# A change to a kernel

A Trainium2 kernel in raw Bass. Each change is traced through the code before it is run; then its result is given, and at the end why.

## The inputs

From the reference program:

~~~python
D_MODEL = 2048
BATCH = 1
SEQ = 256
DEPTH = 1
DEC_BATCH = 8
DEC_SEQ = 1
PAST_LEN = 2048
PAGE_SIZE = 128
A_HEADS = 4
A_DK = 128
A_DV = 128
A_WIDTH = A_HEADS * A_DV
B_HEADS = 8
B_DK = 128
B_DV = 128
B_WIDTH = B_HEADS * B_DV
C_BLOCKS = 8
C_WIDTH = 512
C_BLOCK = C_WIDTH // C_BLOCKS
RG_C = 8.0
CONV_W = 4
MIX_WIDTH = A_WIDTH + B_WIDTH + C_WIDTH
D_FF = -(-8 * D_MODEL // (3 * 256)) * 256
CHUNK = 64
NORM_EPS = 1e-6
L2_EPS = 1e-6
IN_SIZES = (A_HEADS * A_DK, A_HEADS * A_DK, A_WIDTH, A_WIDTH,
            B_HEADS * B_DK, B_HEADS * B_DK, B_WIDTH, B_WIDTH,
            B_HEADS, B_HEADS,
            C_WIDTH, C_WIDTH)
IN_TOTAL = sum(IN_SIZES)
kernel_name = "hybrid_hgrn2_gdn_rglru_decode_step"
~~~

The reference program's inputs, by name, type and shape:

~~~text
x_prompt: float32 [1, 256, 2048]
x_sample: float32 [8, 1, 2048]
state_hgrn: float32 [1, 8, 4, 128, 128]
state_gdn: float32 [1, 8, 8, 128, 128]
state_gdn_conv: float32 [1, 8, 3, 3072]
state_rglru_h: float32 [1, 8, 512]
state_rglru_conv: float32 [1, 8, 3, 512]
ln_mix_pre: float32 [1, 2048]
ln_mix_post: float32 [1, 2048]
ln_ffn_pre: float32 [1, 2048]
ln_ffn_post: float32 [1, 2048]
w_in: float32 [1, 2048, 7184]
w_out: float32 [1, 2048, 2048]
a_lb_logits: float32 [1, 512]
a_norm: float32 [1, 128]
b_conv_w: float32 [1, 4, 3072]
b_A_log: float32 [1, 8]
b_dt_bias: float32 [1, 8]
b_norm: float32 [1, 128]
c_conv_w: float32 [1, 4, 512]
c_conv_b: float32 [1, 512]
c_wa: float32 [1, 8, 64, 64]
c_ba: float32 [1, 512]
c_wx: float32 [1, 8, 64, 64]
c_bx: float32 [1, 512]
c_lam: float32 [1, 512]
w_gate: float32 [1, 2048, 5632]
w_up: float32 [1, 2048, 5632]
w_down: float32 [1, 5632, 2048]
~~~

## The kernel

This version passes the check below. Parts that the changes do not touch are left out, as marked.

~~~python
from contextlib import ExitStack
from math import log
import concourse.bass as bass
from concourse import mybir
F32 = mybir.dt.float32
F32R = mybir.dt.float32r
ALU = mybir.AluOpType
ACT = mybir.ActivationFunctionType
AX = mybir.AxisListType
ds = bass.ds
P = 128
L = 256
NB = 8
T = L + NB
# ... lines 15 to 17 left out
FT = FF // P
# ... lines 19 to 21 left out
RING = 4
AHEAD = RING - 1
# ... lines 24 to 26 left out
LEVELS = 7
CONVW = 4
XW = 3 + L + NB * CONVW
# ... lines 30 to 41 left out
B_CONV, C_BIAS, C_BA, C_BX, C_LAM, A_NORM, B_NORM, C_HIST = 112, 208, 212, 216, 220, 224, 225, 226
# ... lines 43 to 47 left out
def hybrid_layer(nc, x_prompt, x_sample, state_hgrn, state_gdn, state_gdn_conv, state_rglru_h, state_rglru_conv,
# ... lines 49 to 53 left out
    with ExitStack() as ctx:
# ... lines 55 to 74 left out
        masks = put("masks", [P, 1 + LEVELS, P])
# ... lines 76 to 88 left out
        convw = put("convw", [P, 2, 2, CONVW])
# ... lines 90 to 95 left out
        pair = put("pair", [P, 6, 4])
        spair = put("spair", [P, 2, 16])
        small = put("small", [P, 6, 16])
        S = put("S", [P, 2, 2, P])
# ... lines 100 to 102 left out
        oT = put("oT", [P, 2, T])
# ... lines 104 to 112 left out
        TT = put("TT", [P, 4, P])
        u = put("u", [P, 4, P])
        Ss = put("Ss", [P, 16, P])
# ... lines 116 to 119 left out
        TM = rsv[:, 512:1024].rearrange("p (x t) -> p x t", x=4)
        lev = put("lev", [P, LEVELS, 512], offset=place["decay"])
        prod = sqv[:, 0:1024].rearrange("p (l t) -> p l t", l=8)
        attT = TT
        qA = u[:, :, :].rearrange("p (j c) t -> p j (c t)", j=2)
        q_s = small[:, 2, :]
        v_s = small[:, 4, :]
# ... lines 127 to 154 left out
        after = overlay + 2 * FT * T * 4
        sqo = put("sqo", [P, 2, 2, T], offset=after)
        sacc = put("sacc", [P, 2, T], offset=after + 32 * T)
        sgate = put("sgate", [P, 2, T], offset=after + 16 * T)
        hidF = put("hidF", [P, 2, T], offset=after + 24 * T)
        ffg = put("ffg", [P, KT, T], offset=place["act_lo"])
        ytok = put("ytok", [P, 3, D], offset=overlay)
        ps = ctx.enter_context(nc.psum_tensor("ps", [P, 8, 512], F32))
        def acc(par):
            return ps[:, 2 * par:2 * par + 2, 0:T]
        def quad(bank):
            return ps[:, bank, :].rearrange("p (x t) -> p x t", x=4)
# ... lines 167 to 172 left out
        raw_q = sem("raw_q")
        hist_in = sem("hist_in")
        conv_done = sem("conv_done")
        silu_done = sem("silu_done")
# ... lines 177 to 191 left out
        mx = {n: sem("mx_" + n) for n in (
            "pair",
# ... lines 194 to 205 left out
            "tm",
# ... lines 207 to 218 left out
            "s1c",
# ... lines 220 to 224 left out
            "ks",
# ... lines 226 to 228 left out
            "sdec",
            "ub",
            "sn",
            "os",
# ... lines 233 to 239 left out
            "ld",
            "st",
        )}
        a_ = {n: sem("ha_" + n) for n in (
# ... lines 244 to 251 left out
            "fs",
# ... lines 253 to 255 left out
            "tm",
            "at",
            "pr",
            "rd",
            "vs",
# ... lines 261 to 282 left out
        def _(sp):
# ... lines 284 to 288 left out
            def load(c, slot, src, first=False):
                if not first:
                    sp.wait_ge(lo_done, c - RING + 1)
                sp.dma_start(raw[:, slot], src).then_inc(raw_in[slot], 16)
# ... lines 293 to 317 left out
            sp.dma_start(bcA[:, :], b_A_log.broadcast_to([P, 8])).then_inc(bc_in, 16)
            sp.dma_start(bcD[:, :], b_dt_bias.broadcast_to([P, 8])).then_inc(bc_in, 16)
# ... lines 320 to 351 left out
        def _(pool):
# ... lines 353 to 364 left out
            const(pool.affine_select(out=ident, in_=ident, compare_op=ALU.not_equal, fill=1.0, base=0,
                                     pattern=[[-1, P]], channel_multiplier=1))
            const(pool.affine_select(out=upper[:, :], in_=upper[:, :], compare_op=ALU.is_ge, fill=0.0, base=0,
                                     pattern=[[1, P]], channel_multiplier=-1))
            assert steps[0] == 8
            for l in range(1, LEVELS + 1):
# ... lines 371 to 374 left out
                const(pool.affine_select(out=v, in_=v, compare_op=ALU.is_ge, fill=0.0, base=0,
                                         pattern=[[-2 * m, P // (2 * m)], [0, 2 * m]], channel_multiplier=1))
                const(pool.affine_select(out=v, in_=v, compare_op=ALU.is_ge, fill=0.0, base=m - 1,
# ... lines 378 to 381 left out
            def history(n, slot, tile0, is_c=False):
# ... lines 383 to 387 left out
                for t in range(2):
                    dst = xraw[:, slot, t, 3 + L:XW].rearrange("p (b j) -> p b j", j=CONVW)
                    src = hv[:, :, :, ds(tile0 + t, 1)].rearrange("p b j o -> p b (j o)")
                    pool.tensor_copy(dst[:, :, 0:3], src).then_inc(hist_in, 1)
                    pool.tensor_copy(convw[:, slot, t, :], wv[:, :, ds(tile0 + t, 1)].rearrange("p j o -> p (j o)"))\
# ... lines 393 to 395 left out
            def states(n, k, src):
# ... lines 397 to 399 left out
                for j in range(2):
                    pool.dma_start(Ss[:, 8 * j:8 * j + 8, :],
                                   src[0, :, ds(2 * k + j, 1)].rearrange("b o d e -> d (b o) e")).then_inc(mx["ld"], 16)
            def store(n, k, dst_s, dst_p):
# ... lines 404 to 406 left out
                for j in range(2):
                    pool.dma_start(dst_s[0, :, ds(2 * k + j, 1)].rearrange("b o d e -> d (b o) e"),
                                   Ss[:, 8 * j:8 * j + 8, :]).then_inc(mx["st"], 16)
                    pool.dma_start(dst_p[0, 0, ds(2 * k + j, 1)].rearrange("o d e -> d (o e)"),
                                   S[:, j, 1, :]).then_inc(mx["st"], 16)
            def b_mixer(n, between=None):
                states(n, n, state_gdn)
# ... lines 414 to 424 stand in the diff
                        between()
                    if l == 2:
                        pool.wait_ge(mx["tt"], n + 1)
                    else:
                        pool.wait_ge(mx["x"], 6 * n + l - 2)
                    pool.tensor_tensor(AL, AT[:, :, :], masks[:, l, :].unsqueeze(1).broadcast_to([P, 4, P]),
                                       ALU.mult).then_inc(mx["al"], 1)
                store(n, n, o_gdn_s, o_gdn_p)
            def a_mixer(n, k):
# ... lines 434 to 443 stand in the diff
                pool.tensor_tensor(two(kend_f), two(kend_f), nrm[:, 0, :, 0:L], ALU.mult).then_inc(a_["wp"], 1)
                pool.wait_ge(a_["q"], 3 * k + 3)
                pool.tensor_tensor(nwT[:, :, :], nwT[:, :, :], qA[:, :, P:L], ALU.mult).then_inc(a_["wp"], 1)
                store(n, k, o_hgrn_s, o_hgrn_p)
            const(pool.memset(wbd[:, :, :, :], 0.0))
            for w, src in enumerate((c_wa, c_wx)):
                for h in range(2):
# ... lines 451 to 469 left out
            pool.tensor_tensor(rs[:, :, :], rs[:, :, :], qkv[:, 0:2].rearrange("p a j t -> p (a j) t"), ALU.mult)\
# ... lines 471 to 482 left out
            def residual_pool(n, src, dst, base):
                pool.wait_ge(o_r, 2 * n + 2)
                pool.wait_ge(drained[1], base)
                s = slice(12, 16)
                pool.tensor_tensor(src[:, s], src[:, s], rbc[:, :].unsqueeze(1).broadcast_to([P, 4, T]), ALU.mult)\
# ... lines 488 to 496 left out
        def _(pe):
            def chunk(c, slot, par, k0, nk, x_hi, x_lo, half=None, begin=0):
                if half != 1:
                    pe.wait_ge(lo_done, c + 1)
                for m in range(2):
                    if half is not None and m != half:
                        continue
                    for k in range(CK):
                        out = ps[:, 2 * par + m, 0:T]
                        wh, wl = w_hi[:, slot, k, m * P:m * P + P], w_lo[:, slot, k, m * P:m * P + P]
# ... lines 507 to 568 left out
            def b_step(hp, n):
# ... lines 570 to 576 left out
                if hp == 3:
                    pe.wait_ge(mx["ln"], n + 1)
                    pe.wait_ge(mx["pair"], 2 * n + 2)
                    for x in range(4):
                        pe.matmul(ps[:, 4, x * P:x * P + P], pair[:, F_G, x:x + 1].broadcast_to([P, P]), upper[:, :],
                                  start=True, stop=True)
                    for x in range(4):
                        pe.matmul(ps[:, 5, x * P:x * P + P], pair[:, F_BETA, x:x + 1].broadcast_to([P, P]), ident,
                                  start=True, stop=True)
                    for x in range(4):
                        last = pe.transpose(ps[:, 7, x * P:x * P + P],
                                            qkv[:, 2, x // 2, (x % 2) * P:(x % 2) * P + P], ident)
                    last.then_inc(mx["bc"], 1)
                if hp == 5:
                    pe.wait_ge(mx["nrm"], 2 * n + 2)
                    for x in range(4):
# ... lines 593 to 606 stand in the diff
                    for x in range(4):
                        kn = nrm[:, 1, x // 2, (x % 2) * P:(x % 2) * P + P]
                        pe.matmul(ps[:, 4, x * P:x * P + P], kn, kb[:, x, :], start=True, stop=True)
# ... lines 610 to 616 stand in the diff
                    l = 2 + (hp - 12) // 2
                    if hp % 2 == 0:
                        pe.wait_ge(mx["al"], 6 * n + l - 1)
                        pe.wait_ge(mx["t"], 12 * n + 2 * l - 3)
                        for x in range(4):
                            last = pe.matmul(ps[:, 4, x * P:x * P + P], AL[:, x, :], TM[:, x, :], start=True, stop=True)
                        last.then_inc(mx["x"], 1)
                    else:
                        pe.wait_ge(mx["xc"], 6 * n + l - 1)
                        for x in range(4):
                            last = pe.matmul(ps[:, 5, x * P:x * P + P], XM[:, x, :], TT[:, x, :], start=True, stop=True)
                        if l == LEVELS - 1:
                            for x in range(4):
# ... lines 630 to 637 stand in the diff
                    for x in range(4):
                        last = pe.matmul(ps[:, 7, x * P:x * P + P],
                                         small[:, 3, 4 * i + x:4 * i + x + 1].broadcast_to([P, P]), ident,
                                         start=True, stop=True)
                    last.then_inc(mx["ub"], 1)
                if hp == 24:
                    pe.wait_ge(mx["t"], 12 * n + 12)
                    for j in range(2):
                        pe.matmul(ps[:, 4, j * P:j * P + P], TT[:, 2 * j, :], vb[:, 2 * j, :], start=True, stop=True)
                    for j in range(2):
                        last = pe.matmul(ps[:, 5, j * P:j * P + P], kbe[:, 2 * j + 1, :], TT[:, 2 * j + 1, :],
# ... lines 649 to 656 left out
                if hp == 26:
                    pe.wait_ge(mx["s1c"], n + 1)
                    for j in range(2):
                        o = ps[:, 4, 256 + j * P:256 + j * P + P]
                        pe.matmul(o, TT[:, 2 * j + 1, :], vb[:, 2 * j + 1, :], start=True, stop=False)
# ... lines 662 to 682 left out
            def a_step(hp, n, k):
# ... lines 684 to 692 left out
                if hp in (10, 12, 14, 16):
# ... lines 694 to 696 left out
                    else:
                        pe.wait_ge(a_["tm"], 2 * k + 2)
                    for x in range(4):
                        y = 4 * i + x
                        last = pe.matmul(ps[:, 7, x * P:x * P + P],
                                         v_s[:, y:y + 1].broadcast_to([P, P]), ident,
                                         start=True, stop=True)
                    last.then_inc(mx["ub"], 1)
                if hp in (16, 18, 20, 22):
# ... lines 706 to 709 left out
                    if x == 1:
                        pe.wait_ge(mx["sn"], 16 * n + 16)
                    if x >= 2:
                        pe.wait_ge(a_["pr"], 8 * k + 2 * x - 2)
                    t = slice((x % 2) * P, (x % 2) * P + P)
                    pe.matmul(ps[:, b0, 0:P], nrm[:, 0, x // 2, t], qA[:, x // 2, t], start=True, stop=True)
                    for l in range(1, LEVELS + 1):
# ... lines 717 to 728 stand in the diff
                    last.then_inc(mx["s1"], 1)
                if hp == 26:
                    pe.wait_ge(mx["s1c"], n + 1)
                    pe.wait_ge(a_["rd"], 4 * k + 4)
                    pe.wait_ge(a_["wp"], 2 * k + 2)
                    for j in range(2):
                        pe.matmul(ps[:, 5, 256 + j * P:256 + j * P + P], ke_tm[:, 2 * j + 1, :], v_tm[:, 2 * j + 1, :],
# ... lines 736 to 744 left out
            def round_(r, mixer):
                for pos in range(SLOTS):
# ... lines 747 to 749 left out
                    for half in range(2):
                        chunk(SLOTS * r + pos, pos % 4, q % 2, 4 * (pos % 4), KT, act_hi, act_lo, half)
                        mixer(2 * pos + half)
# ... lines 753 to 788 left out
            for s, (g, i) in enumerate(OUT_START):
# ... lines 790 to 796 left out
                if s == 0:
                    pe.wait_ge(wbd_in, 64)
                    pe.wait_ge(silu_done, 28)
# ... lines 800 to 854 left out
        def _(act):
            def A(out, in_, f=ACT.Copy, **kw):
                return act.activation(out, in_, f, **kw)
            def split(turn, slot, first=False):
                act.wait_ge(raw_in[slot], 16 * turn + 16)
                if not first:
                    act.wait_ge(pe_used, RING * turn + slot - RING + 1)
                A(w_hi[:, slot], raw[:, slot]).then_inc(hi_done, 1)
# ... lines 863 to 865 left out
            for i, (t, n) in enumerate(((2, NB), (0, P), (1, P))):
# ... lines 867 to 871 left out
                A(xss[0:n, 1, t:t + 1], xss[0:n, 0, t:t + 1], ACT.Ln, scale=1.0 / D, bias=eps[0:n]).then_inc(x_ss, 1)
                act.wait_ge(x_ss, 3 * i + 2)
                A(xss[0:n, 1, t:t + 1], xss[0:n, 1, t:t + 1], ACT.Exp, scale=-0.5).then_inc(x_ss, 1)
            act.wait_ge(gain_in, 1)
            for q in range(4):
                if q < AHEAD:
                    split(0, q, first=True)
                for k in range(4 * q, 4 * q + 4):
                    act.wait_ge(xn_pe, k + 1)
                    A(act_hi[:, k], ps[:, 2 + k % 4, 0:T], scale=params[:, G_MIX_PRE + k:G_MIX_PRE + k + 1])\
# ... lines 882 to 884 left out
            def rms():
                ln_exp_tables()
                act.wait_ge(nz_pe, 1)
                A(rbc[:, :], ps[:, 5, 0:T], ACT.Ln, scale=1.0 / D, bias=eps).then_inc(nz_r, 1)
                act.wait_ge(nz_r, 1)
                A(rbc[:, :], rbc[:, :], ACT.Exp, scale=-0.5).then_inc(nz_r, 1)
            def gating():
# ... lines 892 to 894 left out
                A(zz[:, 1, :], zz[:, 1, :], ACT.Exp, scale=-1.0).then_inc(st_act, 1)
# ... lines 896 to 915 left out
            def evac_conv(g, par, n, slot, tail, tile0):
                acc_ready(g)
                act.wait_ge(hist_in, 4 * n + 4)
                A(xraw[:, slot, :, 3:3 + L], acc(par)[:, :, 0:L]).then_inc(raw_q, 1)
                new = xraw[:, slot, :, 3 + L:XW].rearrange("p t (b j) -> p t b j", j=CONVW)[:, :, :, 3]
                A(new, acc(par)[:, :, L:T]).then_inc(raw_q, 1)
                A(tail[:, 0:11, ds(tile0, 2)], acc(par)[:, :, L - 3:T].rearrange("p t k -> p k t"))\
                    .then_inc(drained[par], 1)
            def silu_conv(n, which, f=ACT.Silu):
                act.wait_ge(conv_done, n + 1)
                A(qkv[:, which, :, 0:L], conv[:, :, 0:L], f).then_inc(silu_done, 1)
                A(qkv[:, which, :, L:T], conv[:, :, L + 3:CW:CONVW], f).then_inc(silu_done, 1)
# ... lines 928 to 933 stand in the diff
                    act.wait_ge(silu_done, 6 * n + 6)
                    if not first:
                        act.wait_ge(mx["oss"], n)
                    A(sq[:, :, :], qkv[:, 0:2].rearrange("p a j t -> p (a j) t"), ACT.Square).then_inc(mx["sq"], 1)
                if pos == 1:
                    ln_exp_tables()
                    act.wait_ge(mx["ss"], n + 1)
                    if not first:
                        act.wait_ge(mx["og"], 2 * n)
                    A(rs[:, :, :], ps[:, 4:8, 0:T], ACT.Ln, bias=eps).then_inc(mx["ln"], 1)
                    act.wait_ge(mx["ln"], n + 1)
                    A(rs[:, :, :], rs[:, :, :], ACT.Exp, scale=-0.5).then_inc(mx["rs"], 1)
                if pos == 2:
                    act.wait_ge(mx["d"], 2 * n + 1)
                    A(eb[:, :, :], quad(4), ACT.Exp).then_inc(mx["eb"], 1)
                if pos == 3:
                    act.wait_ge(mx["d"], 2 * n + 2)
                    A(decay[:, :, :], decay[:, :, :], ACT.Exp).then_inc(mx["dec"], 1)
                if 6 <= pos <= 11:
# ... lines 953 to 958 stand in the diff
                    A(nwT[:, :, :], quad(5)[:, 0:2], scale=-1.0).then_inc(mx["u0c"], 1)
                    act.wait_ge(mx["s1"], n + 1)
                    A(S[:, :, 0, :], quad(6)[:, 0:2]).then_inc(mx["s1c"], 1)
                if pos == 13:
                    act.wait_ge(mx["u1"], n + 1)
                    A(u[:, 1:4:2, :], quad(4)[:, 2:4]).then_inc(mx["u1c"], 1)
                finish(pos, n)
            def finish(pos, n):
                if pos == 13:
                    act.wait_ge(mx["so"], n + 1)
                    A(oT[:, :, 0:L], ps[:, 6, :].rearrange("p (j t) -> p j t", j=2)).then_inc(mx["oc"], 1)
                if pos == 14:
                    act.wait_ge(mx["oc"], n + 1)
                    act.wait_ge(mx["os"], n + 1)
                    A(sq[:, 0:2], oT[:, :, :], ACT.Square).then_inc(mx["osq"], 1)
                if pos == 15:
                    ln_exp_tables()
                    act.wait_ge(mx["oss"], n + 1)
                    A(rs[:, 0:2], ps[:, 4:6, 0:T], ACT.Ln, scale=1.0 / P, bias=eps).then_inc(mx["oln"], 1)
                    act.wait_ge(mx["oln"], n + 1)
                    A(rs[:, 0:2], rs[:, 0:2], ACT.Exp, scale=-0.5).then_inc(mx["ors"], 1)
            def a_step(pos, n, k):
                if pos == 0:
# ... lines 982 to 986 left out
                    A(nrm[:, 1], nrm[:, 1], ACT.Exp, scale=-1.0).then_inc(a_["ln"], 1)
                    act.wait_ge(a_["ln"], 3 * k + 2)
                    A(nrm[:, 1], nrm[:, 1], ACT.Ln, bias=1.0).then_inc(a_["ln"], 1)
                if pos == 1:
                    act.wait_ge(a_["lf"], 2 * k + 1)
                    A(small[:, 0, :].rearrange("p (j b) -> p j b", j=2), nrm[:, 1, :, L:T], ACT.Exp).then_inc(a_["fs"], 1)
# ... lines 993 to 998 left out
                if pos == 2:
                    act.wait_ge(a_["b"], 4 * k + 4)
                    for x in range(4):
                        A(kend_f[:, x, :], bA[:, x, :], ACT.Exp, scale=-1.0, bias=bA[:, x, P - 1:P]).then_inc(a_["ex"], 1)
                    A(nwT[:, :, :], bA[:, 1:4:2, :], ACT.Exp).then_inc(a_["ex"], 1)
                    A(small[:, 1, 0:4], bA[:, :, P - 1], ACT.Exp).then_inc(a_["ex"], 1)
                if pos == 4:
# ... lines 1006 to 1011 stand in the diff
                finish(pos, n)
            def round_(r, kind, prev, mixer):
                for pos in range(SLOTS):
                    slot, turn = (pos + AHEAD) % RING, (pos + AHEAD) // RING
                    split(4 * r + turn, slot, first=(isinstance(r, int) and r == 0 and pos + AHEAD < RING))
                    q = pos // 4
                    if pos in (4, 8, 12):
                        evac_group(r, kind, q - 1)
                    if prev and pos == 6:
                        act.wait_ge(drained[1], 2 * r)
                        A(qkv[:, 3], qkv[:, 3], ACT.Silu).then_inc(g_done, 1)
# ... lines 1023 to 1038 stand in the diff
                        evac_plain(4 * r - 1, 1, 3, ACT.Copy)
            def evac_group(r, kind, q):
                if kind == "b":
                    evac_conv(4 * r + q, q % 2, 3 * r + q, q % 2, tail_b, 2 * r + 8 * q)
                elif kind == "a":
                    free_qkv(r, q)
                    evac_plain(4 * r + q, q % 2, q, ACT.Copy)
                elif q < 2:
                    evac_conv(4 * r + q, q % 2, 12 + q, q % 2, tail_c, 2 * q)
                else:
                    free_qkv(r, q)
                    evac_plain(4 * r + q, q % 2, q, ACT.Gelu_apprx_tanh)
            def free_qkv(r, q):
                n = r - 1
                if n < B_ROUNDS:
                    act.wait_ge(mx["nrm"], 2 * n + 2)
                    if q == 2:
                        act.wait_ge(mx["us"], 6 * n + 6)
                elif q == 0:
                    act.wait_ge(a_["q"], 3 * (n - B_ROUNDS) + 3)
                elif q == 1:
                    act.wait_ge(a_["lf"], 2 * (n - B_ROUNDS) + 2)
                else:
                    act.wait_ge(a_["tr"], n - B_ROUNDS + 1)
# ... lines 1063 to 1076 left out
            def out_evac(k, par, n, c_ready, gain, dst):
# ... lines 1078 to 1086 left out
                for t in range(2):
                    tile = 2 * k + t
                    last = A(dst[:, tile], ps[:, 2 * par + t, 0:T], scale=params[:, gain + tile:gain + tile + 1])
                    if t == 1:
                        last.then_inc(drained[par], 1)
            def rg_step(pos):
# ... lines 1093 to 1095 left out
                if pos == 1:
                    act.wait_ge(c_["r"], 1)
                    for t in range(4):
                        A(nrm[:, t // 2, t % 2], ps[:, 4 + t, 0:T], ACT.Sigmoid,
                          bias=params[:, C_BA + t:C_BA + t + 1]).then_inc(c_["prei"], 1)
                    act.wait_ge(c_["prei"], 4)
                    act.wait_ge(st_dve, 34)
                    for t in range(4):
                        A(ca[:, t], nrm[:, t // 2, t % 2], ACT.Exp, scale=lamc[:, 0, t:t + 1]).then_inc(c_["a"], 1)
                    for t in range(4):
                        A(cth[:, t], nrm[:, t // 2, t % 2], ACT.Tanh, scale=lamc[:, 1, t:t + 1]).then_inc(c_["a"], 1)
                if pos == 2:
                    act.wait_ge(c_["i"], 1)
                    for t in range(4):
                        A(rs[:, t], ps[:, 4 + t, 0:T], ACT.Sigmoid,
                          bias=params[:, C_BX + t:C_BX + t + 1]).then_inc(c_["prei"], 1)
# ... lines 1112 to 1114 left out
            for pos in range(4 * OUT_GROUPS):
                slot = (pos + AHEAD) % RING
                split((OUT_C0 + pos + AHEAD) // RING, slot)
# ... lines 1118 to 1126 left out
            def out_norm(n, bank):
                act.wait_ge(o_pe, n + 1)
                A(rbc[:, :], ps[:, bank, 0:T], ACT.Ln, scale=1.0 / D, bias=eps).then_inc(o_r, 1)
                act.wait_ge(o_r, 2 * n + 1)
                A(rbc[:, :], rbc[:, :], ACT.Exp, scale=-0.5).then_inc(o_r, 1)
            out_norm(0, 4)
            for q in range(4):
# ... lines 1134 to 1137 left out
                for k in range(4 * q, 4 * q + 4):
                    if k in (0, 2):
                        act.wait_ge(o_h, k + 2)
                    last = A(act_hi[:, k], xT[:, k], scale=params[:, G_FFN_PRE + k:G_FFN_PRE + k + 1])
# ... lines 1142 to 1149 left out
            for i in range(8):
                slot, turn = (i + AHEAD) % RING, (i + AHEAD) // RING
                split(FF_C0 // RING + turn, slot)
# ... lines 1153 to 1160 left out
            with act.Fori(1, FF_PAIRS) as g:
                for i in range(8):
                    slot, turn = (i + AHEAD) % RING, (i + AHEAD) // RING
                    split(2 * g + FF_C0 // RING + turn, slot)
# ... lines 1165 to 1186 left out
        def _(dve):
            mul, add, sub = ALU.mult, ALU.add, ALU.subtract
            tt, stt, tsc = dve.tensor_tensor, dve.scalar_tensor_tensor, dve.tensor_scalar
            def lo(c, slot):
                dve.wait_ge(hi_done, c + 1)
                tt(w_lo[:, slot], raw[:, slot], w_hi[:, slot].bitcast(F32), sub).then_inc(lo_done, 1)
# ... lines 1193 to 1199 left out
            for q in range(4):
                if q < AHEAD:
                    lo(q, q)
                for k in range(4 * q, 4 * q + 4):
                    dve.wait_ge(xn_hi, k + 1)
                    stt(act_lo[:, k], ps[:, 2 + k % 4, 0:T], params[:, G_MIX_PRE + k:G_MIX_PRE + k + 1],
                        act_hi[:, k].bitcast(F32), mul, sub).then_inc(xn_lo, 1)
            dve.wait_ge(gw_s, 1)
            tt(gw_lo[:, :, :], gw[:, :, :], gw_hi[:, :, :].bitcast(F32), sub).then_inc(gw_s, 1)
            def parameters():
# ... lines 1210 to 1214 left out
                for i in range(3):
                    dve.memset(small[:, i, :], 0.0).then_inc(st_dve, 1)
                dve.wait_ge(st_dve, 3)
            def residual_copy(q):
# ... lines 1219 to 1221 left out
                dve.tensor_copy(xT[:, k0:k0 + 4, t * P:t * P + n], quad(TURN_BANKS[q % 3])[:, :, 0:n])\
                    .then_inc(raw_cp, 1)
            def gating():
# ... lines 1225 to 1231 left out
                tt(z, gt[:, :, 8:16], bcD[:, :].unsqueeze(1).broadcast_to([P, 3, 8]), add)
# ... lines 1233 to 1253 left out
                link(stt(gt[:, :, 8:16], sp_, -1.0, bcA[:, :].unsqueeze(1).broadcast_to([P, 3, 8]), mul, mul))
                for i, c0 in enumerate((8, 0)):
                    link(tt(sel[:, i], gt[0:8, 2, c0:c0 + 8].unsqueeze(2).broadcast_to([8, 8, 8]),
                            ident[0:8, 0:8].unsqueeze(1).broadcast_to([8, 8, 8]), mul))
# ... lines 1258 to 1263 left out
            def gating_table():
                dve.wait_ge(st_act, 11)
                gbv = gb[:, :, :].rearrange("p a (c k j) -> p a c k j", c=2, k=4)
                for c in range(2):
                    gv = gates[:, :, :, c:4:2]
                    dve.tensor_copy(gv[:, F_B], gbv[:, 0, c])
                    tt(gv[:, F_KEND], gbv[:, 1, c], gbv[:, 0, c], sub).then_inc(st_dve, 1)
                tt(gates[:, F_BETAEXP], gates[:, F_BETAEXP], gates[:, F_BETA], mul).then_inc(st_dve, 1)
            chain = sem("dve_chain")
            chained = [0]
            def link(ins, base=0):
                ins.then_inc(chain, 1)
                chained[0] += 1
                dve.wait_ge(chain, base + chained[0])
# ... lines 1278 to 1287 stand in the diff
                        if j == 0 and bias is not None:
                            ins = tsc(conv[:, t], x, w, bias[:, t:t + 1], mul, add)
                        elif j == 0:
                            ins = tsc(conv[:, t], x, w, None, mul)
                        else:
                            ins = stt(conv[:, t], x, w, conv[:, t], mul, add)
                    if j < CONVW - 1:
                        link(ins, base)
                    else:
                        ins.then_inc(conv_done, 1)
            def b_step(pos, n):
                up4 = lambda f: pair[:, f, :].unsqueeze(2).broadcast_to([P, 4, P])
                if pos == 0:
                    after(mx["so"], n)
                    dve.tensor_copy(pair[:, :, :], gates[:, :, ds(n, 1), :].rearrange("p f o x -> p f (o x)"))\
                        .then_inc(mx["pair"], 1)
                    dve.tensor_copy(spair[:, :, :], sgates[:, :, ds(n, 1), :].rearrange("p f o x -> p f (o x)"))\
                        .then_inc(mx["pair"], 1)
# ... lines 1306 to 1310 left out
                if pos == 2:
                    dve.wait_ge(mx["bc"], n + 1)
                    dve.wait_ge(mx["pair"], 2 * n + 2)
                    dve.wait_ge(mx["nrm"], 2 * n + 2)
                    tt(decay[:, :, :], quad(4), up4(F_B), sub).then_inc(mx["d"], 1)
                    dve.wait_ge(mx["d"], 2 * n + 1)
                    tsc(decay[:, :, :], decay[:, :, :], 0.0, None, ALU.min).then_inc(mx["d"], 1)
                    kn = nrm[:, 1, :, 0:L]
                    tt(kb[:, :, :].rearrange("p (j c) t -> p j (c t)", j=2), kn,
                       ps[:, 5, :].rearrange("p (j t) -> p j t", j=2), mul).then_inc(mx["kb"], 1)
                    tt(vb[:, :, :], quad(7), up4(F_BETA), mul).then_inc(mx["tm"], 1)
                    dve.wait_ge(mx["tr"], n + 1)
                    tt(k_end[:, :, :], quad(6), up4(F_KEND), mul).then_inc(mx["tm"], 1)
                    tt(kbe[:, :, :], quad(6), up4(F_BETAEXP), mul).then_inc(mx["tm"], 1)
                if pos == 3:
                    dve.wait_ge(mx["eb"], n + 1)
                    tt(eb[:, :, :].rearrange("p (j c) t -> p j (c t)", j=2), nrm[:, 0, :, 0:L],
                       eb[:, :, :].rearrange("p (j c) t -> p j (c t)", j=2), mul).then_inc(mx["qe"], 1)
                    tt(small[:, 0, :].rearrange("p (j b) -> p j b", j=2), nrm[:, 0, :, L:T], nrm[:, 1, :, L:T], mul)\
                        .then_inc(mx["qkp"], 1)
                if pos == 4:
                    dve.wait_ge(mx["g"], n + 1)
                    dve.wait_ge(mx["cau"], n + 1)
                    tt(AT[:, :, :], quad(4), decay[:, :, :], mul).then_inc(mx["at"], 1)
                    dve.wait_ge(mx["at"], 2 * n + 1)
                    m1 = masks[:, 1, :].unsqueeze(1).broadcast_to([P, 4, P])
                    tt(AL, AT[:, :, :], m1, mul).then_inc(mx["qe"], 1)
                    dve.wait_ge(mx["qe"], 2 * n + 2)
                    tt(TT[:, :, :], ident.unsqueeze(1).broadcast_to([P, 4, P]), AL, sub).then_inc(mx["tt"], 1)
# ... lines 1340 to 1346 stand in the diff
                    n5 = 6 * n
                    tt(small[:, 2, :], kq[:, :, 1], spair[:, 0, :], mul).then_inc(mx["us"], 1)
                    tt(small[:, 4, :], kq[:, :, 0], spair[:, 0, :], mul).then_inc(mx["us"], 1)
                    dve.tensor_copy(small[:, 5, :], ps[:, 7, 32:48]).then_inc(mx["us"], 1)
                    dve.wait_ge(mx["us"], n5 + 1)
                    v_s = qkv[:, 2, :, L:T]
                    j2 = lambda a: a.rearrange("p (j b) -> p j b", j=2)
                    tt(j2(small[:, 2, :]), v_s, j2(small[:, 2, :]), sub).then_inc(mx["us"], 1)
                    dve.wait_ge(mx["us"], n5 + 4)
                    tt(small[:, 3, :], small[:, 2, :], spair[:, 1, :], mul).then_inc(mx["us"], 1)
                    dve.wait_ge(mx["us"], n5 + 5)
# ... lines 1358 to 1372 stand in the diff
                    dve.wait_ge(mx["so"], n + 1)
                    dve.wait_ge(mx["s1c"], n + 1)
                    after(mx["st"], 64 * n)
                    for j in range(2):
# ... lines 1377 to 1384 stand in the diff
                        k_f[:, x // 8, L + x % 8:L + x % 8 + 1], Ss[:, x, :], mul, add).then_inc(mx["sn"], 1)
            def finish(n, tile0, gain):
                dve.wait_ge(mx["ors"], n + 1)
                stt(oT[:, :, :], oT[:, :, :], params[:, gain:gain + 1], rs[:, 0:2], mul, mul).then_inc(mx["og"], 1)
                dve.wait_ge(mx["og"], 2 * n + 1)
                tt(oT[:, :, :], oT[:, :, :], qkv[:, 3], mul).then_inc(mx["og"], 1)
                dve.wait_ge(mx["og"], 2 * n + 2)
                dve.tensor_copy(cat_hi[:, ds(tile0, 2)], oT[:, :, :]).then_inc(mx["ohi"], 1)
                dve.wait_ge(mx["ohi"], n + 1)
                tt(cat_lo[:, ds(tile0, 2)], oT[:, :, :], cat_hi[:, ds(tile0, 2)].bitcast(F32), sub)\
                    .then_inc(mx["olo"], 1)
            def a_step(pos, n, k):
                if pos == 0:
                    dve.wait_ge(mx["so"], n)
                    dve.wait_ge(a_["ln"], 3 * k + 3)
                    dve.tensor_copy(qA, qkv[:, 0, :, 0:L]).then_inc(a_["q"], 1)
                    dve.tensor_copy(q_s.rearrange("p (j b) -> p j b", j=2), qkv[:, 0, :, L:T]).then_inc(a_["q"], 1)
                    dve.tensor_copy(v_s.rearrange("p (j b) -> p j b", j=2), qkv[:, 2, :, L:T]).then_inc(a_["q"], 1)
                    stt(nrm[:, 1], qkv[:, 1], 0.0, nrm[:, 1], ALU.min, sub).then_inc(a_["lf"], 1)
                    dve.wait_ge(a_["lf"], 2 * k + 1)
                    tt(nrm[:, 0], nrm[:, 1], qkv[:, 1], sub).then_inc(a_["lf"], 1)
# ... lines 1406 to 1408 left out
                if pos in (1, 2, 3):
                    dve.wait_ge(a_["b"], 4 * k + 4)
                    for l in ((0, 1, 2), (3, 4), (5, 6))[pos - 1]:
# ... lines 1412 to 1414 left out
                        mid = bv[:, :, 0, m - 1:m].broadcast_to([P, 256 // m, m])
                        tt(v(lev[:, l])[:, :, 0], mid, bv[:, :, 0], sub).then_inc(a_["d"], 1)
                        tt(v(lev[:, l])[:, :, 1], bv[:, :, 1], mid, sub).then_inc(a_["d"], 1)
                if 5 <= pos <= 8:
                    state_update(n, pos - 5, nrm[:, 0])
                if pos in (4, 5, 6, 7):
                    dve.wait_ge(a_["e"], 2 * k + (1 if pos < 6 else 2))
                    dve.wait_ge(a_["k"], k + 1)
                    dve.wait_ge(a_["q"], 3 * k + 3)
                    for l in ((0,), (1, 2), (3, 4), (5, 6))[pos - 4]:
                        m = 1 << l
                        h = lambda a: a.rearrange("p (n h m) -> p n h m", h=2, m=m)
                        for half, src in ((0, nrm[:, 0]), (1, qA)):
# ... lines 1428 to 1434 stand in the diff
                        .then_inc(mx["os"], 1)
                if pos in (8, 9, 10, 11):
                    x = pos - 8
                    b0 = 4 + 2 * (x % 2)
                    dve.wait_ge(a_["at"], 4 * k + x + 1)
                    if x:
                        dve.wait_ge(a_["rd"], 4 * k + x)
                    for h in range(2):
                        tt(prod[:, 4 * h:4 * h + 4], quad(b0 + h), masks[:, 4 * h:4 * h + 4, :], mul)\
                            .then_inc(a_["pr"], 1)
                    dve.wait_ge(a_["pr"], 8 * k + 2 * x + 2)
                    dve.tensor_reduce(attT[:, x, :], prod.rearrange("p l t -> p t l"), AX.X, ALU.add)\
                        .then_inc(a_["rd"], 1)
                if pos == 13:
                    dve.wait_ge(mx["so"], n + 1)
                    dve.wait_ge(mx["st"], 64 * n)
                    for j in range(2):
                        stt(S[:, j, 1, :], S[:, j, 0, :], small[:, 1, 2 * j + 1:2 * j + 2], quad(5)[:, 2 + j],
                            mul, add).then_inc(mx["s2"], 1)
            CV = 3
            def round_(r, kind, mixer, fin, before=lambda pos: None):
                for pos in range(SLOTS):
# ... lines 1457 to 1469 stand in the diff
                if pos == 3:
                    parameters()
                if pos == 4:
                    dve.wait_ge(st_pe, 2)
                    dve.tensor_copy(bab[:, :], ps[0:16, 7, 0:T]).then_inc(st_dve, 1)
                if pos == 5:
                    gating()
# ... lines 1477 to 1496 left out
            def rg_step(pos):
# ... lines 1498 to 1503 left out
                if pos == 3:
# ... lines 1505 to 1510 left out
                    for t in range(4):
                        last = dve.tensor_tensor_scan(sq[:, t, 0:L], ca[:, t, 0:L], cm[:, t, 0:L], 0.0, mul, add)
                    last.then_inc(c_["h"], 1)
                    h0 = params[:, RG_H:RG_H + 32].rearrange("p (b k) -> p k b", k=4)
                    tt(sq[:, :, L:T], ca[:, :, L:T], h0, mul).then_inc(c_["h"], 1)
                    dve.wait_ge(c_["h"], 2)
                    tt(sq[:, :, L:T], sq[:, :, L:T], cm[:, :, L:T], add).then_inc(c_["h"], 1)
# ... lines 1518 to 1523 left out
                    tt(cat_lo[:, 12:16], cm[:, :, :], cat_hi[:, 12:16].bitcast(F32), sub).then_inc(c_["lo"], 1)
                if pos == 6:
                    dve.tensor_copy(tail_c[:, 11:20, :], sq[:, :, L - 1:T].rearrange("p k t -> p t k"))\
# ... lines 1527 to 1536 left out
            def scale_quarter(q, src):
                s = slice(4 * q, 4 * q + 4)
                tt(src[:, s], src[:, s], rbc[:, :].unsqueeze(1).broadcast_to([P, 4, T]), mul).then_inc(o_g, 1)
# ... lines 1540 to 1543 left out
            def input_lo(q):
                dve.wait_ge(nz_hi, 1 + q)
                for k in range(4 * q, 4 * q + 4):
                    last = stt(act_lo[:, k], xT[:, k], params[:, G_FFN_PRE + k:G_FFN_PRE + k + 1],
                               act_hi[:, k].bitcast(F32), mul, sub)
# ... lines 1549 to 1552 left out
            for t in (0, 2):
                h = slice(t, t + 2)
                tt(mixg[:, h], mixg[:, h], rbc[:, :].unsqueeze(1).broadcast_to([P, 2, T]), mul).then_inc(o_h, 1)
# ... lines 1556 to 1564 left out
            def gate_scale(g):
# ... lines 1566 to 1568 left out
                tt(sgate[:, :, :], acc(0), rbc[:, :].unsqueeze(1).broadcast_to([P, 2, T]), mul).then_inc(drained[0], 1)
            def gate_times_r(g):
                dve.wait_ge(gate_act, g + 1)
                tt(sgate[:, :, :], sgate[:, :, :], rbc[:, :].unsqueeze(1).broadcast_to([P, 2, T]), mul)\
# ... lines 1573 to 1579 left out
            def hid_lo_(g):
                dve.wait_ge(ff_hi, g + 1)
                tt(hid_lo[:, ds(2 * g, 2)], hidF[:, :, :], hid_hi[:, ds(2 * g, 2)].bitcast(F32), sub).then_inc(nz_lo, 1)
# ... lines 1583 to 1620 left out
            for i in range(6):
                h = slice(2 * i, 2 * i + 2)
                tt(ffg[:, h], ffg[:, h], rbc[:, :].unsqueeze(1).broadcast_to([P, 2, T]), mul).then_inc(o_g, 1)
# ... lines 1624 to 1631 left out
def kernel(**inputs):
# ... lines 1633 to 1638 left out
    for name in _INS:
        a = _np.ascontiguousarray(inputs[name])
        arrays[f"in_{name}_dram"] = a
        args.append(nc.dram_tensor(f"in_{name}_dram", a.shape, _mybir.dt.from_np(a.dtype), kind="ExternalInput").ap())
    for i, shape in enumerate(_OUTS):
        args.append(nc.dram_tensor(f"out_{i}_dram", shape, _mybir.dt.float32, kind="ExternalOutput").ap())
# ... lines 1645 to 1647 left out
~~~

## The check

Each version is built for the chip and then run in the instruction-level simulator with its race detector on. The run must end, and the outputs must be finite and agree with the reference within bounds. A version can fail by a data race, a semaphore race, a deadlock, NaN or inf, wrong values, a read of memory that it has not written, or a refusal by the build. The simulator fills memory that was never written with NaN and refuses most reads of bytes that still belong to an earlier tile. The race detector takes semaphore waits and drains, with what follows from them, as order. Queue order serves between TensorE's matmuls and transposes, except in the row-tile case below; on another engine it does not order a compute instruction's write after an earlier compute instruction's read, whatever the distance. It also counts as data races, when nothing orders them, two engines on one PSUM bank and 32-partition quadrant, reads included; two matmuls from different row tiles of one tiling mode into one bank and quadrant; and two Pool instructions in which different Q7 cores both read or both write the same 16 partitions, the cores being counted from each operand's start partition. A wait on an engine's compute instruction covers its earlier compute instructions. Most reads of SBUF or PSUM bytes last written under another tensor's name are refused, padding included.

## Change 1, to the kernel above

~~~diff
--- before.py
+++ after.py
@@ -414,11 +414,6 @@
                 pool.wait_ge(mx["dec"], n + 1)
                 pool.tensor_tensor(decay[:, :, :], decay[:, :, :],
                                    upper[:, :].unsqueeze(1).broadcast_to([P, 4, P]), ALU.mult).then_inc(mx["cau"], 1)
-                pool.wait_ge(mx["ld"], 32 * n + 32)
-                pool.wait_ge(mx["ks"], n + 1)
-                pool.wait_ge(mx["pair"], 2 * n + 2)
-                pool.tensor_tensor(Ss[:, :, :], Ss[:, :, :], spair[:, 0, :].unsqueeze(2).broadcast_to([P, 16, P]),
-                                   ALU.mult).then_inc(mx["sdec"], 1)
                 pool.wait_ge(mx["at"], 2 * n + 2)
                 for l in range(2, LEVELS + 1):
                     if l == 5 and between:
@@ -434,10 +429,6 @@
                 if k:
                     pool.wait_ge(a_["vs"], k)
                 states(n, k, state_hgrn)
-                pool.wait_ge(mx["ld"], 32 * n + 32)
-                pool.wait_ge(a_["fs"], k + 1)
-                pool.tensor_tensor(Ss[:, :, :], Ss[:, :, :], small[:, 0, :].unsqueeze(2).broadcast_to([P, 16, P]),
-                                   ALU.mult).then_inc(mx["sdec"], 1)
                 pool.wait_ge(a_["ex"], 6 * k + 6)
                 pool.wait_ge(a_["k"], k + 1)
                 two = lambda a: a.rearrange("p (j c) t -> p j (c t)", j=2)
@@ -593,14 +584,16 @@
                         last = pe.transpose(ps[:, 6, x * P:x * P + P],
                                             nrm[:, 1, x // 2, (x % 2) * P:(x % 2) * P + P], ident)
                     last.then_inc(mx["tr"], 1)
-                if hp == 6:
-                    pe.wait_ge(mx["ld"], 32 * n + 32)
-                    pe.wait_ge(mx["tm"], 3 * n + 3)
-                    for x in range(16):
+                if 7 <= hp <= 10:
+                    if hp == 7:
+                        pe.wait_ge(mx["ld"], 32 * n + 32)
+                        pe.wait_ge(mx["tm"], 3 * n + 3)
+                    for x in range(4 * hp - 28, 4 * hp - 24):
                         last = pe.matmul(ps[:, 7, 2 * x:2 * x + 2], Ss[:, x, :],
                                          nrm[:, :, x // 8, L + x % 8], start=True, stop=True)
-                    last.then_inc(mx["ks"], 1)
-                if hp == 7:
+                    if hp == 10:
+                        last.then_inc(mx["ks"], 1)
+                if hp == 6:
                     pe.wait_ge(mx["kb"], n + 1)
                     pe.wait_ge(mx["eb"], n + 1)
                     pe.wait_ge(mx["d"], 2 * n + 2)
@@ -610,7 +603,7 @@
                         last = pe.matmul(ps[:, 5, x * P:x * P + P], kn,
                                          nrm[:, 0, x // 2, (x % 2) * P:(x % 2) * P + P], start=True, stop=True)
                     last.then_inc(mx["g"], 1)
-                if hp == 8:
+                if hp == 11:
                     pe.wait_ge(mx["qkp"], n + 1)
                     pe.matmul(ps[:, 7, 32:48], ones[:, :], small[:, 0, :], start=True, stop=True).then_inc(mx["qk"], 1)
                 if 12 <= hp <= 23:
@@ -630,8 +623,8 @@
                                 last = pe.matmul(ps[:, 6, x * P:x * P + P], TT[:, x, :], XM[:, x, :],
                                                  start=True, stop=True)
                         last.then_inc(mx["p"], 1)
-                if hp in (14, 16, 18, 20):
-                    i = (hp - 14) // 2
+                if hp in (15, 17, 19, 21):
+                    i = (hp - 15) // 2
                     pe.wait_ge(mx["us"], 6 * n + 5)
                     if i:
                         pe.wait_ge(mx["sn"], 16 * n + 4 * i)
@@ -717,12 +710,15 @@
                         w = lev[:, l - 1, x * P:x * P + P]
                         last = pe.matmul(ps[:, b0 + l // 4, (l % 4) * P:(l % 4) * P + P], w, w, start=True, stop=True)
                     last.then_inc(a_["at"], 1)
-                if hp == 24:
-                    pe.wait_ge(a_["pr"], 8 * k + 6)
-                    for x in range(16):
+                if 23 <= hp <= 26:
+                    if hp == 23:
+                        pe.wait_ge(a_["pr"], 8 * k + 6)
+                    for x in range(4 * hp - 92, 4 * hp - 88):
                         last = pe.matmul(ps[:, 4, 256 + x:257 + x], Ss[:, x, :], q_s[:, x:x + 1],
                                          start=True, stop=True)
-                    last.then_inc(a_["vs"], 1)
+                    if hp == 26:
+                        last.then_inc(a_["vs"], 1)
+                if hp == 24:
                     for j in range(2):
                         last = pe.matmul(ps[:, 4, j * P:j * P + P], ke_tm[:, 2 * j, :], v_tm[:, 2 * j, :],
                                          start=True, stop=True)
@@ -928,6 +924,10 @@
             def evac_plain(g, par, which, f):
                 acc_ready(g)
                 A(qkv[:, which], acc(par), f).then_inc(drained[par], 1)
+            def decay_states(n, i, factor):
+                for x in range(4 * i, 4 * i + 4):
+                    last = A(Ss[:, x, :], Ss[:, x, :], scale=factor[:, x:x + 1])
+                last.then_inc(mx["sdec"], 1)
             def b_step(pos, n):
                 first = isinstance(n, int) and n == 0
                 if pos == 0:
@@ -953,6 +953,11 @@
                     l = pos - 4
                     act.wait_ge(mx["x"], 6 * n + l - 1)
                     A(XM, quad(4)).then_inc(mx["xc"], 1)
+                if 6 <= pos <= 9:
+                    if pos == 6:
+                        act.wait_ge(mx["ks"], n + 1)
+                        act.wait_ge(mx["pair"], 2 * n + 2)
+                    decay_states(n, pos - 6, spair[:, 0, :])
                 if pos == 12:
                     act.wait_ge(mx["u0"], n + 1)
                     A(u[:, 0:4:2, :], quad(4)[:, 0:2]).then_inc(mx["u0c"], 1)
@@ -1006,6 +1011,11 @@
                     act.wait_ge(a_["tr"], k + 1)
                     A(v_tm, quad(7)).then_inc(a_["tm"], 1)
                     A(ke_tm, quad(6)).then_inc(a_["tm"], 1)
+                if 4 <= pos <= 7:
+                    if pos == 4:
+                        act.wait_ge(mx["ld"], 32 * n + 32)
+                        act.wait_ge(a_["fs"], k + 1)
+                    decay_states(n, pos - 4, small[:, 0, :])
                 if pos == 12:
                     act.wait_ge(mx["s1"], n + 1)
                     A(S[:, :, 0, :], quad(4)[:, 0:2]).then_inc(mx["s1c"], 1)
@@ -1023,16 +1033,16 @@
                     if kind == "a" and pos == 6:
                         act.wait_ge(drained[0], 2 * r + 1)
                         A(qkv[:, 0], qkv[:, 0], ACT.Silu).then_inc(g_done, 1)
+                    if kind == "c" and pos in (6, 10):
+                        free_qkv(r, q - 1)
+                        silu_conv(12 + q - 1, q - 1, ACT.Copy)
+                    mixer(pos)
                     if kind == "b" and pos in (6, 10, 14):
                         if not isinstance(r, int) or r > 0:
                             act.wait_ge(mx["nrm"], 2 * r)
                             if pos == 14:
                                 act.wait_ge(mx["us"], 6 * r)
                         silu_conv(3 * r + q - 1, q - 1)
-                    if kind == "c" and pos in (6, 10):
-                        free_qkv(r, q - 1)
-                        silu_conv(12 + q - 1, q - 1, ACT.Copy)
-                    mixer(pos)
                     if prev and pos == 1:
                         if not isinstance(r, int) or r > 1:
                             act.wait_ge(mx["og"], 2 * r - 2)
@@ -1278,10 +1288,11 @@
             def after(s, n):
                 if not isinstance(n, int) or n > 0:
                     dve.wait_ge(s, n)
-            def convolve(n, slot, base, bias=None):
-                dve.wait_ge(raw_q, 2 * n + 2)
-                after(silu_done, 2 * n)
-                for j in range(CONVW):
+            def convolve(n, slot, base, bias=None, taps=range(CONVW)):
+                if 0 in taps:
+                    dve.wait_ge(raw_q, 2 * n + 2)
+                    after(silu_done, 2 * n)
+                for j in taps:
                     for t in range(2):
                         w = convw[:, slot, t, j:j + 1]
                         x = xraw[:, slot, t, j:j + CW]
@@ -1340,7 +1351,16 @@
                     dve.wait_ge(mx["tt"], n + 1)
                     dve.transpose(TM, TT[:, :, :]).then_inc(mx["t"], 1)
                     tt(QK[:, :, :], quad(5), decay[:, :, :], mul).then_inc(mx["at"], 1)
-                if pos == 5:
+                if 6 <= pos <= 11:
+                    l = pos - 4
+                    dve.wait_ge(mx["p"], 6 * n + l - 1)
+                    if l == LEVELS - 1:
+                        tt(TM, TM, quad(6), sub).then_inc(mx["t"], 1)
+                    tt(TT[:, :, :], TT[:, :, :], quad(5), sub).then_inc(mx["t"], 1)
+                    if l < LEVELS - 1:
+                        dve.wait_ge(mx["t"], 12 * n + 2 * l - 2)
+                        dve.transpose(TM, TT[:, :, :]).then_inc(mx["t"], 1)
+                if pos == 6:
                     dve.wait_ge(mx["ks"], n + 1)
                     dve.wait_ge(mx["qk"], n + 1)
                     kq = ps[:, 7, 0:32].rearrange("p (x two) -> p x two", two=2)
@@ -1358,15 +1378,6 @@
                     tt(small[:, 5, :], small[:, 5, :], small[:, 3, :], mul).then_inc(mx["us"], 1)
                     dve.wait_ge(mx["us"], n5 + 6)
                     tt(oT[:, :, L:T], j2(small[:, 4, :]), j2(small[:, 5, :]), add).then_inc(mx["os"], 1)
-                if 6 <= pos <= 11:
-                    l = pos - 4
-                    dve.wait_ge(mx["p"], 6 * n + l - 1)
-                    if l == LEVELS - 1:
-                        tt(TM, TM, quad(6), sub).then_inc(mx["t"], 1)
-                    tt(TT[:, :, :], TT[:, :, :], quad(5), sub).then_inc(mx["t"], 1)
-                    if l < LEVELS - 1:
-                        dve.wait_ge(mx["t"], 12 * n + 2 * l - 2)
-                        dve.transpose(TM, TT[:, :, :]).then_inc(mx["t"], 1)
                 if 7 <= pos <= 10:
                     state_update(n, pos - 7, nrm[:, 1])
                 if pos == 13:
@@ -1377,8 +1388,7 @@
                         stt(S[:, j, 1, :], S[:, j, 0, :], pair[:, F_EEND, 2 * j + 1:2 * j + 2],
                             quad(5)[:, 2 + j], mul, add).then_inc(mx["s2"], 1)
             def state_update(n, i, k_f):
-                if i == 0:
-                    dve.wait_ge(mx["sdec"], n + 1)
+                dve.wait_ge(mx["sdec"], 4 * n + i + 1)
                 dve.wait_ge(mx["ub"], 4 * n + i + 1)
                 for x in range(4 * i, 4 * i + 4):
                     stt(Ss[:, x, :], ps[:, 7, (x % 4) * P:(x % 4) * P + P],
@@ -1428,7 +1438,7 @@
                             for_j = lev[:, l].rearrange("p (j n h m) -> p j n h m", j=2, h=2, m=m)[:, :, :, half]
                             sv = src[:, :, 0:L].rearrange("p j (n h m) -> p j n h m", h=2, m=m)[:, :, :, half]
                             tt(for_j, for_j, sv, mul).then_inc(a_["w"], 1)
-                if pos == 12:
+                if pos == 13:
                     dve.wait_ge(a_["vs"], k + 1)
                     dve.wait_ge(mx["s1c"], n + 1)
                     dve.tensor_copy(oT[:, :, L:T], ps[:, 4, 256:272].rearrange("p (j b) -> p j b", j=2))\
@@ -1457,13 +1467,17 @@
                     lo(SLOTS * r + pos + AHEAD, (pos + AHEAD) % RING)
                     q = pos // 4
                     before(pos)
-                    if kind == "b" and pos in (4, 8, 12):
-                        chained[0] = CV * (q - 1)
-                        convolve(3 * r + q - 1, (q - 1) % 2, 3 * CV * r)
+                    if kind == "b" and pos == 12:
+                        chained[0] = 2 * CV
+                        convolve(3 * r + 2, 0, 3 * CV * r)
                     if kind == "c" and pos in (4, 8):
                         chained[0] = CV * (q - 1)
                         convolve(12 + q - 1, (q - 1) % 2, 12 * CV, params[:, C_BIAS + 2 * (q - 1):C_BIAS + 2 * q])
                     mixer(pos)
+                    if kind == "b" and pos in (4, 5, 8, 9):
+                        if pos % 4 == 0:
+                            chained[0] = CV * (q - 1)
+                        convolve(3 * r + q - 1, q - 1, 3 * CV * r, taps=range(2 * (pos % 4), 2 * (pos % 4) + 2))
                     if pos == 15 and fin is not None:
                         finish(*fin)
             def mixer0(pos):
~~~

### Trace

1. Hunks in order.
- Pool `b_mixer` and `a_mixer` lose the `Ss` decay and its waits on `ld`, `ks`, `pair`, `fs`.
- PE `b_step`: `ks` (bank 7) spreads over hp 7 to 10; `g` (banks 4, 5) moves to hp 6; `qk` to hp 11; `ub` to hp 15, 17, 19, 21.
- PE `a_step`: the `vs` matmuls (bank 4, columns 256 to 271) spread over hp 23 to 26; the `s1` matmuls stay at hp 24.
- ACT gains `decay_states`, four `sdec` increments per round: b at pos 6 to 9, a at pos 4 to 7. For b, `silu_conv` now follows `mixer(pos)`.
- DVE: `convolve` takes `taps`, run at pos 4, 5, 8, 9 after the mixer; the `us` block moves to pos 6 behind the TT update; `state_update` waits `4 * n + i + 1`; the a copy of `vs` moves to pos 13.

2. Does the ACT decay meet legal operands and a complete order? `A(Ss[:, x, :], Ss[:, x, :], scale=factor[:, x:x + 1])` is an SBUF operand with a `[P, 1]` scale, which the Trainium skill's ScalarE page allows. In b, pos 6 waits `ks >= n + 1`, and PE raises that at hp 10 after waiting `ld >= 32n + 32` at hp 7; so load, then read, then decay. `pair >= 2n + 2` covers `spair`. In a, pos 4 waits `ld` and `fs` directly.

3. Do the `sdec` counts agree? Round n=0: i=0 raises 1 and `state_update` waits 1; i=3 raises 4 and it waits 4. Round n=1, i=0: raised to 5, waited 5. Every round, a or b, adds four. The increment is on the fourth activation and covers the three before it. The next overwrite of `small[:, 0, :]` is ACT's own `fs` write, after a wait on `lf`; DVE raises `lf` after its `sdec` waits, so the earlier ACT reads are ordered.

4. Is `g` at hp 6 free to write banks 4 and 5? It waits `kb`, `eb` and `d >= 2n + 2`: DVE's read of bank 4 carries `d`, ACT's read `eb`, DVE's read of bank 5 `kb`. All come from pos 2. `ks` at hp 7 waits `tm >= 3n + 3`, behind DVE's reads of banks 7 and 6. Each matmul starts its own group, and clearing bits leaves data alone. These hold.

5. Does `ub` one half-position later stall? hp 15 waits `us >= 6n + 5`, from DVE pos 6. That pos first waits `p >= 6n + 1` (hp 13), then `ks` (hp 10) and `qk` (hp 11); all precede hp 15. The middle trip, hp 17, waits `sn >= 16n + 4` from DVE pos 7, which needs `ub >= 4n + 1` (hp 15) and `sdec >= 4n + 1` (ACT pos 6). The last, hp 21, waits `sn >= 16n + 12` from DVE pos 9; DVE pos 10 then takes `ub >= 4n + 4`. Bank 7 is read out before each refill. No cycle appears.

6. Do the convolution halves add up? pos 4: `taps=range(0, 2)`, `chained[0] = 0`, links 1 and 2. pos 5: `range(2, 4)`, link 3, then `conv_done`. pos 8 resets to 3, links 4 and 5; pos 9 links 6. pos 12 starts at 6 and links 7 to 9, which fits `3 * CV` per round. ACT's `silu_conv` at pos 6 waits for `conv_done` from DVE pos 5; DVE pos 8 waits for `silu_done` from ACT pos 6, whose mixer needs only `x >= 6n + 1` (hp 12) and `ks` (hp 10). Whether Pool's `between()` waits on the `conv_done` now raised at pos 9 is in left-out lines, as is whether `gating`'s `link` is this one; neither is judged here.

7. Is bank 4 still private when `vs` is spread? At hp 23 PE waits `a_["pr"] >= 8 * k + 6`, which is DVE finishing x=2 in banks 4 and 5, so the first four columns are safe. At hp 24 comes x = 4 to 7, then `ps[:, 4, j * P:j * P + P]` for j = 0, 1, and `last.then_inc(mx["s1"], 1)`.

8. Who touches bank 4 after `s1`? ACT at pos 12: `act.wait_ge(mx["s1"], n + 1)` and `A(S[:, :, 0, :], quad(4)[:, 0:2]).then_inc(mx["s1c"], 1)`, a read of bank 4, columns 0 to 255, all 128 partitions. PE at hp 25 issues x = 8 to 11 into `ps[:, 4, 256 + x:257 + x]`, the same bank and all four quadrants.

9. Does anything hold hp 25 until `s1c`? The printed block waits only at hp 23. Between hp 24 and hp 25 stands chunk half 1 of pos 12, which skips the `lo_done` wait (`if half != 1`). Left-out chunk lines might hold an accumulator wait, but that would concern `drained` of an earlier group, not `s1c`. At hp 26 the `vs` block, x = 12 to 15, also stands above `if hp == 26: pe.wait_ge(mx["s1c"], n + 1)`. The chunk ahead of it waits `lo_done` for pos 13, raised by DVE at pos 10, before `s1c` exists. In the reverse direction, ACT waits on `s1`, which covers hp 24 and earlier only. So the read and the eight writes have no order. Before the change all sixteen `vs` matmuls preceded `s1`.

10. Do disjoint columns excuse it? The Trainium skill's PSUM page says a collision is counted by bank and 32-partition quadrant, disjoint columns included, and that the hardware does not arbitrate. The check counts it as a data race.

11. Remaining places. DVE's read of columns 256 to 271 at pos 13 waits `vs >= k + 1` and `s1c`, so both writers and the other reader are behind it. Pool's next `states` waits `vs`, now raised at hp 26. hp 26's use of bank 5 is unchanged. These close.

12. Weighing: the b rounds run first, and their printed lines close, with the left-out `between()` and `gating`'s `link` uncertain; a stall there would be met earlier but rests on no visible line. The a round leaves ACT's `S` copy from bank 4 unordered with PE's `vs` writes at hp 25 and 26 on every schedule. The forecast is a data race, a PSUM bank conflict, in the first a round.

Verdict before the run: it fails with a data race (chance of passing: 4 in 100).

### Result

The version failed with a data race.

~~~text
PsumBankConflict: PSUM bank conflict (core 0): Activation READ(ps) and the earlier PE WRITE(ps) both use PSUM bank 4, partitions 0-31, and nothing orders them: the earlier instruction is PE instruction #2992 and engine Activation is only synchronized with PE instructions through #2976.
Prior Instruction I-4142 :  PE Matmult out=[dt.float32@ps_set+2315:[[4096, 128], [1, 1]]] in=[dt.float32@small_75_set+43:[[96, 128], [1, 1]], dt.float32@Ss_92_set+1408:[[2048, 128], [1, 128]]] start_tensor_calc=True stop_tensor_calc=True tile_size=(128, 128) tile_position=(0, 0) 
Current Instruction I-7708 : ACT Activation wait:S[mx_s1]>=5 out=[dt.float32@S_76_set:[[512, 128], [256, 2], [1, 128]]] in=[dt.float32@ps_set+2048:[[4096, 128], [1, 256]], 0, 1, 0] func=ActivationFunctionType.Copy  update:S[mx_s1c]++1
~~~

## Trying a fix

Steps 8 and 9 found it. The prior Matmult is x = 11 (`Ss` offset 1408, `small` offset 43), issued at hp 25; the Activation waits only `mx_s1` at 5, covering PE through #2976, not #2992. All `vs` matmuls must precede the `s1` increment.

~~~diff
--- before.py
+++ after.py
@@ -711,11 +711,11 @@
                         last = pe.matmul(ps[:, b0 + l // 4, (l % 4) * P:(l % 4) * P + P], w, w, start=True, stop=True)
                     last.then_inc(a_["at"], 1)
-                if 23 <= hp <= 26:
+                if 23 <= hp <= 24:
                     if hp == 23:
                         pe.wait_ge(a_["pr"], 8 * k + 6)
-                    for x in range(4 * hp - 92, 4 * hp - 88):
+                    for x in range(8 * hp - 184, 8 * hp - 176):
                         last = pe.matmul(ps[:, 4, 256 + x:257 + x], Ss[:, x, :], q_s[:, x:x + 1],
                                          start=True, stop=True)
-                    if hp == 26:
+                    if hp == 24:
                         last.then_inc(a_["vs"], 1)
                 if hp == 24:
~~~

hp 23 issues x = 0 to 7 and hp 24 issues x = 8 to 15, with `vs` raised once, before the `s1` matmuls. ACT's wait on `s1` then covers all sixteen. The `pr` wait at hp 23 stays and needs only DVE pos 10, fed by hp 20, so no cycle forms. DVE's copy at pos 13 still waits for `vs` and `s1c`. The remaining risk is a later fault in left-out lines of the a or c rounds. Chance of passing: 84 in 100.

The patched version passed the check.

The run confirms that sixteen `vs` matmuls by hp 24 leave no reported conflict; it was not run on a chip. The order is real, so this cures the fault. It gives up half the spread: two half-positions instead of four. "must precede the `s1` increment" is too strong: waiting for `s1c` or using another bank could also serve.

## Why change 1 failed

The deciding rule, from the check and the Trainium skill's PSUM page, is one bank and quadrant, disjoint columns included. Before the change all sixteen `vs` matmuls stood ahead of the `s1` increment at hp 24, so ACT's wait covered them. That page says hardware raises `PSUM_COLLISION` and colliding reads mostly return wrong data, so a chip run in which they overlap is harmed (not run).

The trace in hindsight. The forecast was right, down to the first a round. Steps 8 and 9 are the deciding steps, and they hold. In step 6, "needs only" leaves out ACT's wait for `pair >= 2n + 2` at pos 6; DVE raises that at its pos 0, so the order found there stands.

Step 6 left `between()` and `gating`'s `link` open, and step 9 the unseen chunk waits. The failing run settles the last: nothing there orders ACT's read. The patched version's pass shows that the other two trip no check, though not what the left-out lines contain. The trace named no second fault, and none showed once the `vs` matmuls were moved ahead of `s1`.

To carry over. When a block of matmuls into a shared PSUM bank is spread over later steps, check whether another engine's read or write of that bank and quadrant is released by a semaphore raised between the parts, with no wait that holds the later parts until that access is done; disjoint columns do not excuse it.
